# A change to a kernel

A Trainium2 kernel in raw Bass. Each change is traced through the code before it is run; then its result is given, and at the end why.

## The inputs

From the reference program:

~~~python
D_MODEL = 1024
BATCH = 1
SEQ = 512
DEPTH = 2
NORM_EPS = 1e-6
D_FF = 2816
FFN_RES_SCALE = 0.5
REL_BUCKETS = 32
REL_MAX_DIST = 128
GDN_HEADS = 4
GDN_DK = 128
GDN_DV = 128
GDN_CONV = 4
GDN_CHUNK = 64
NSA_HEADS = 8
NSA_GROUPS = 2
NSA_DK = 96
NSA_DV = 64
CMP_LEN = 32
CMP_STRIDE = 16
CMP_HIDDEN = 256
SEL_LEN = 64
SEL_TOPK = 16
WINDOW = 512
Q_BLOCK = 128
GLA_HEADS = 4
GLA_DK = 64
GLA_DV = 128
GLA_RANK = 16
GLA_TAU = 16
GLA_CHUNK = 16
N_BRANCH = 3
MASK_VALUE = -1e30
D_IN = sum(width for _, width in IN_COLUMNS)
kernel_name = "hybrid_gdn_nsa_gla_macaron"
~~~

The reference program's inputs, by name, type and shape:

~~~text
x: float32 [1, 512, 1024]
rel_bias: float32 [32, 8]
ffn1_norm_pre: float32 [2, 1024]
ffn1_w_gate_up: float32 [2, 1024, 5632]
ffn1_w_down: float32 [2, 2816, 1024]
ffn1_norm_post: float32 [2, 1024]
mix_norm_pre: float32 [2, 1024]
w_in: float32 [2, 1024, 8432]
gdn_conv_w: float32 [2, 4, 1536]
gdn_a_log: float32 [2, 4]
gdn_dt_bias: float32 [2, 4]
gdn_norm_w: float32 [2, 128]
nsa_pe_k: float32 [2, 32, 96]
nsa_cmp_k_w1: float32 [2, 3072, 256]
nsa_cmp_k_w2: float32 [2, 256, 96]
nsa_pe_v: float32 [2, 32, 64]
nsa_cmp_v_w1: float32 [2, 2048, 256]
nsa_cmp_v_w2: float32 [2, 256, 64]
gla_gate_w: float32 [2, 16, 256]
gla_gate_b: float32 [2, 256]
gla_norm_w: float32 [2, 128]
w_branch_gdn: float32 [2, 512, 1024]
w_branch_nsa: float32 [2, 512, 1024]
w_branch_gla: float32 [2, 512, 1024]
w_out: float32 [2, 1024, 1024]
mix_norm_post: float32 [2, 1024]
ffn2_norm_pre: float32 [2, 1024]
ffn2_w_gate_up: float32 [2, 1024, 5632]
ffn2_w_down: float32 [2, 2816, 1024]
ffn2_norm_post: float32 [2, 1024]
~~~

## The kernel

This version passes the check below. Parts that the changes do not touch are left out, as marked.

~~~python
from contextlib import ExitStack
import concourse.bass as bass
from concourse import mybir
F32 = mybir.dt.float32
F32R = mybir.dt.float32r
ALU = mybir.AluOpType
ACT = mybir.ActivationFunctionType
AX = mybir.AxisListType.X
P = 128
D = 1024
S = 512
DEPTH = 2
FF = 2816
NT = S // P
KD = D // P
# ... lines 16 to 18 left out
GDN_H = 4
GDN_C = 64
NSA_H = 8
# ... lines 22 to 25 left out
NCMP = 31
CMP_LEN = 32
CMP_STRIDE = 16
# ... lines 29 to 37 left out
RLEN = 1024
WLEN = RLEN - P
PARAM_COLS = {}
_at = 0
for _name, _n in (("ffn1_pre", KD), ("mix_pre", KD), ("ffn2_pre", KD), ("conv", 48), ("gdn_norm", 1),
# ... lines 43 to 55 left out
def sbuf(nc, name, shape, dtype):
    return nc.sbuf_tensor(f"{name}_{nc.next_id()}", shape, dtype)
def phase(nc, names):
    return {n: nc.alloc_semaphore(name=f"{n}_{nc.next_id()}") for n in names}
def retire(nc, sems):
    nums = sorted(s.num for s in sems.values())
    first = nums[0]
    for a, b in zip(nums, nums[1:] + [None]):
        if b != a + 1:
            nc.sync.sem_clear(range(first, a + 1))
            first = b
# ... lines 67 to 69 left out
def load(nc, out, in_):
    s = phase(nc, ["load"])
# ... lines 72 to 83 left out
    e.matmul(out, w_hi, m_hi, start=start, stop=False, skip_group_check=True)
    e.matmul(out, w_lo, m_hi, start=False, stop=False, skip_group_check=True)
    return e.matmul(out, w_hi, m_lo, start=False, stop=stop, skip_group_check=True)
HALF = 4
STREAM = []
FIRST_JOB = {}
def _stream():
    column = lambda kind, n: [(kind, n, i) for i in range(2)]
    gate = lambda b, chunk: [("gate", (b, chunk), i) for i in range(2)]
    merge = lambda b, chunk: gate(b, chunk) + [("branch", (b, chunk), 0)]
    heads = [j for half in range(4) for j in
             [x for c in range(3) for x in column("gla", 3 * half + c)] + merge(0, half)]
    for name, jobs in (("gdn_prepare", [x for c in range(3) for x in gate(2, c)]),
                       ("gdn", [x for n in range(NSA_CHUNKS) for x in column("nsa", n)]),
                       ("gdn_out", gate(2, 3)),
                       ("compress", [x for c in range(4, KD) for x in merge(0, c)]),
                       ("heads", heads),
                       ("gla_prepare", [x for c in range(4, KD) for x in gate(2, c)]),
                       ("gla", [x for c in range(KD) for x in merge(1, c)]),
                       ("last", [("branch", (2, c), 0) for c in range(KD)])):
        FIRST_JOB[name] = len(STREAM)
        STREAM.extend(jobs)
_stream()
# ... lines 107 to 118 stand in the diff
        for job in jobs:
            self.sum_of.append(n)
            n += job[5]
        self.branches = [n for n, x in enumerate(sums) if x[0] == "branch"]
        self.stores = [n for n, x in enumerate(sums) if x[0] in ("store", "tanh")]
    def width(self, j):
        return HALF * (self.jobs[j][0] if j < self.n else P)
    def load(self, e, j):
        w = self.width(j)
        if j - 1 - self.split > 0:
            e.wait_ge(self.s["b_lo"], j - 1 - self.split)
        e.dma_start(self.raw[:, j % 2, 0:w], self.src(j)[:, 0:w]).then_inc(self.s[f"b_raw{j % 2}"], 16)
    def loads(self, e):
        for j in range(self.loaded, self.n + 2):
            self.load(e, j)
        self.loads_done(e)
    def loads_done(self, e):
        slot = (self.n + 1) % 2
        if n := (self.n + 1) // 2 + 1 - self.loaded // 2:
            e.wait_ge(self.s[f"b_raw{slot}"], 16 * n)
    def hi(self, e, j):
        n = self.width(j)
        if j >= self.loaded:
            e.wait_ge(self.s[f"b_raw{j % 2}"], 16 * (j // 2 + 1 - self.loaded // 2))
        if j >= 2:
            e.wait_ge(self.s["b_acc"], j - 1)
        e.copy(self.hi_[:, j % 2, 0:n], self.raw[:, j % 2, 0:n]).then_inc(self.s["b_hi"], 1)
    def lo(self, e, j):
        n = self.width(j)
        e.wait_ge(self.s["b_hi"], j + 1 - self.split)
        e.tensor_tensor(self.lo_[:, j % 2, 0:n], self.raw[:, j % 2, 0:n], self.hi_[:, j % 2, 0:n].bitcast(F32),
                        ALU.subtract).then_inc(self.s["b_lo"], 1)
    def bank(self, n):
        return self.banks[n % len(self.banks)]
    def mm(self, e, j, part=None):
        w, m_hi, m_lo, k0, first, last = self.jobs[j]
        if j >= self.split and part != 1:
            e.wait_ge(self.s["b_lo"], j + 1 - self.split)
        m = self.sum_of[j]
        if first and m >= len(self.banks) and part != 1:
            self._read(e, m - len(self.banks))
        for k in range(HALF // 2 if part == 1 else 0, HALF // 2 if part == 0 else HALF):
            ins = mm3(e, self.bank(m)[0:w, :], self.hi_[:, j % 2, k * w:(k + 1) * w], self.lo_[:, j % 2, k * w:(k + 1) * w],
                      m_hi[:, k0 + k, :], m_lo[:, k0 + k, :], first and k == 0, last and k == HALF - 1)
        if part != 0:
            ins.then_inc(self.s["b_acc"], 1)
# ... lines 165 to 171 left out
    def out(self, e, n):
        kind, dst = self.sums[n]
        if kind == "branch":
            return
        self._sum_ready(e, n)
        if kind == "gate":
            done = [b for b in self.branches if b < n]
            if done:
                e.wait_ge(self.s["b_pr"], len(done))
            e.activation(self.sg[:, :], self.bank(n)[:, :], ACT.Tanh, scale=0.5).then_inc(self.s["b_out"], 1)
        else:
            i = self.stores.index(n)
            if i >= 2:
                e.wait_ge(self.s[f"b_st{i % 2}"], 16 * (i // 2))
            w = dst.shape[0]
            if kind == "tanh":
                e.activation(self.stage[0:w, i % 2, :], self.bank(n)[0:w, :], ACT.Tanh, scale=0.5).then_inc(self.s["b_out"], 1)
            else:
                e.copy(self.stage[0:w, i % 2, :], self.bank(n)[0:w, :]).then_inc(self.s["b_out"], 1)
            self._read(e, n)
            e.dma_start(dst, self.stage[0:w, i % 2, :]).then_inc(self.s[f"b_st{i % 2}"], 16)
    def product(self, e, n):
        i = self.branches.index(n)
        first, chunk = self.sums[n][1]
# ... lines 196 to 198 left out
        if first:
            out = self.merged[:, bass.ds(chunk, 1), :].rearrange("p a n -> p (a n)")
        elif i:
# ... lines 202 to 204 left out
    def add(self, e, n):
        i = self.branches.index(n)
        first, chunk = self.sums[n][1]
        if first:
# ... lines 209 to 216 left out
def column_jobs(w, h_hi, h_lo):
    return [(w, h_hi, h_lo, i * HALF, i == 0, i == 1) for i in range(2)]
def merge_jobs(h_hi, h_lo, o_hi, o_lo, chunk, first):
    jobs = column_jobs(P, h_hi, h_lo) + [(P, o_hi, o_lo, 0, True, True)]
    return jobs, [("gate", None), ("branch", (first, chunk))]
def norm_transpose(nc, C, w_pre, h_hi, h_lo, raw, first):
    s = phase(nc, ["xn0", "xn1", "tr", "hi", "first0", "first1"])
    x, ps, rstd = C["x"], C["ps"], C["rstd"]
    with ExitStack() as ctx:
        xn = ctx.enter_context(sbuf(nc, "nt_xn", [P, NT, D], F32))
        with nc.Block() as block:
            @block.sync
            def _(e):
                load_first(e, s, raw, first)
            @block.scalar
            def _(e):
                for t in range(NT):
                    for half in range(2):
                        e.wait_ge(s["tr"], 2 * t + half + 1)
                        for b in range(4):
                            k = 4 * half + b
                            ins = e.mul(h_hi[:, k, t * P:(t + 1) * P], ps[2 * t + half][:, b * P:(b + 1) * P], w_pre[:, k:k + 1])
# ... lines 239 to 244 left out
            def _(e):
                for t in range(0, NT, 2):
                    e.tensor_scalar(xn[:, t, :], x[:, t, :], rstd[:, t:t + 1], None, ALU.mult).then_inc(s["xn0"], 1)
                for t in range(NT):
                    for half in range(2):
                        e.wait_ge(s["hi"], 2 * t + half + 1)
                        for b in range(4):
                            k = 4 * half + b
                            e.scalar_tensor_tensor(out=h_lo[:, k, t * P:(t + 1) * P], in0=ps[2 * t + half][:, b * P:(b + 1) * P],
                                                   scalar=w_pre[:, k:k + 1], in1=h_hi[:, k, t * P:(t + 1) * P].bitcast(F32),
# ... lines 255 to 267 left out
def load_first(e, s, raw, first):
    for u in range(2):
        n = first[u].shape[-1]
        e.dma_start(raw[:, u, 0:n], first[u]).then_inc(s[f"first{u}"], 16)
    for u in range(2):
        e.wait_ge(s[f"first{u}"], 16)
def weight_buffers(nc, ctx):
    hi = ctx.enter_context(sbuf(nc, "w_hi", [P, 2, D], F32R))
    lo = ctx.enter_context(sbuf(nc, "w_lo", [P, 2, D], F32R))
    return hi, lo
def ffn_gate_up(nc, C, l, raw, w_gu, h_hi, h_lo, a_hi, a_lo, first):
    s = phase(nc, ["raw0", "raw1", "hi0", "hi1", "lo0", "lo1", "acc0", "acc1", "silu", "act", "ahi", "alo", "first0", "first1"])
    ps = C["ps"]
    with ExitStack() as ctx:
        hi, lo = weight_buffers(nc, ctx)
        sg = ctx.enter_context(sbuf(nc, "sg", [P, S], F32))
        a32 = ctx.enter_context(sbuf(nc, "a32", [P, S], F32))
        RAW, HI, LO, ACC = ([s[n + "0"], s[n + "1"]] for n in ("raw", "hi", "lo", "acc"))
        FREE = [s["silu"], s["act"]]
        with nc.Block() as block:
            @block.sync
            def _(e):
                for u in range(2):
                    e.sem_inc(RAW[u], 16)
                with e.Fori(1, KF) as it:
                    for u in range(2):
                        e.wait_ge(LO[u], it + 1)
                        e.dma_start(raw[:, u, :], w_gu[l, it, u]).then_inc(RAW[u], 16)
                for u in range(2):
                    e.wait_ge(LO[u], KF + 1)
                load_first(e, s, raw, first)
            @block.tensor
            def _(e):
                for u in range(2):
                    e.sem_inc(ACC[u], 1)
                with e.Fori(0, KF) as it:
                    for u in range(2):
# ... lines 305 to 307 left out
                        for k in range(KD):
                            ins = mm3(e, ps[u][:, :], hi[:, u, k * P:(k + 1) * P], lo[:, u, k * P:(k + 1) * P],
                                      h_hi[:, k, :], h_lo[:, k, :], k == 0, k == KD - 1)
                        ins.then_inc(ACC[u], 1)
            @block.scalar
            def _(e):
                def split_hi(it, u):
                    e.wait_ge(RAW[u], 16 * (it + 1))
                    e.wait_ge(ACC[u], it + 1)
                    e.copy(hi[:, u, :], raw[:, u, :]).then_inc(HI[u], 1)
                e.sem_inc(s["silu"], 1)
                def silu(it):
                    e.wait_ge(ACC[0], it + 2)
                    e.wait_ge(s["act"], it + 1)
                    e.activation(sg[:, :], ps[0][:, :], ACT.Silu).then_inc(s["silu"], 1)
# ... lines 323 to 327 left out
                with e.Fori(0, KF - 1) as it:
                    split_hi(it + 1, 0)
                    silu(it)
                    split_hi(it + 1, 1)
                    a_hi_copy(it)
                silu(KF - 1)
                a_hi_copy(KF - 1)
            @block.vector
            def _(e):
                for n in ("lo0", "lo1", "act", "alo"):
                    e.sem_inc(s[n], 1)
                def split_lo(it, u):
                    e.wait_ge(HI[u], it + 1)
                    e.tensor_tensor(lo[:, u, :], raw[:, u, :], hi[:, u, :].bitcast(F32), ALU.subtract).then_inc(LO[u], 1)
                def act(it):
                    e.wait_ge(ACC[1], it + 2)
                    e.wait_ge(s["silu"], it + 2)
# ... lines 345 to 359 left out
def contract(nc, C, l, raw, w_rows, kc, m_hi, m_lo, w_post, res):
    s = phase(nc, ["raw0", "raw1", "hi0", "hi1", "lo0", "lo1", "used0", "used1", "wp", "wpr", "y0", "y1", "tr", "sq", "ss",
                   "sqrt", "rstd", "t", "x0", "x1", "ssx", "rsx"])
    ps, x, rstd_x = C["ps"], C["x"], C["rstd"]
    pairs = kc // 2
    with ExitStack() as ctx:
        hi, lo = weight_buffers(nc, ctx)
# ... lines 367 to 373 left out
        RAW, HI, LO, USED = ([s[n + "0"], s[n + "1"]] for n in ("raw", "hi", "lo", "used"))
        with nc.Block() as block:
            @block.sync
            def _(e):
                for u in range(2):
                    e.sem_inc(RAW[u], 16)
                with e.Fori(1, pairs) as it:
                    for u in range(2):
                        e.wait_ge(LO[u], it + 1)
                        e.dma_start(raw[:, u, :], w_rows[l, it, u]).then_inc(RAW[u], 16)
# ... lines 384 to 390 left out
            def _(e):
                with e.Fori(0, pairs) as it:
                    for u in range(2):
                        e.wait_ge(RAW[u], 16 * (it + 1))
                        e.wait_ge(USED[u], it + 1)
                        e.copy(hi[:, u, :], raw[:, u, :]).then_inc(HI[u], 1)
# ... lines 397 to 400 left out
                def squares(t):
                    e.wait_ge(s["tr"], t + 1)
                    for half in range(2):
                        n = 2 * t + half
                        if n >= 2:
                            e.wait_ge(s["sq"], n - 1)
                        e.activation(junk[:, half, :], ps[n][:, :], ACT.Square, accum_out=ssq[:, t, half:half + 1]).then_inc(s["sq"], 1)
# ... lines 408 to 414 left out
                squares(0)
                for t in range(NT):
                    if t + 1 < NT:
                        squares(t + 1)
# ... lines 419 to 427 left out
            def _(e):
                e.sem_inc(LO[0], 1)
                e.sem_inc(LO[1], 1)
                with e.Fori(0, pairs) as it:
                    for u in range(2):
                        e.wait_ge(HI[u], it + 1)
                        e.tensor_tensor(lo[:, u, :], raw[:, u, :], hi[:, u, :].bitcast(F32), ALU.subtract).then_inc(LO[u], 1)
# ... lines 435 to 463 left out
            def _(e):
                e.sem_inc(USED[0], 1)
                e.sem_inc(USED[1], 1)
                def pair(it, first, last):
                    for u in range(2):
                        e.wait_ge(HI[u], it + 1)
                        e.wait_ge(LO[u], it + 2)
                        for c in range(KD):
                            ins = mm3(e, ps[c][:, :], hi[:, u, c * P:(c + 1) * P], lo[:, u, c * P:(c + 1) * P],
                                      m_hi[:, 2 * it + u, :], m_lo[:, 2 * it + u, :], first and u == 0, last and u == 1)
                        ins.then_inc(USED[u], 1)
                pair(0, True, False)
                with e.Fori(1, pairs - 1) as it:
                    pair(it, False, False)
                pair(pairs - 1, False, True)
                e.wait_ge(s["y0"], KD // 2)
                e.wait_ge(s["y1"], KD // 2)
                for t in range(NT):
                    for c in range(KD):
                        ins = e.transpose(ps[2 * t + c // 4][:, (c % 4) * P:(c % 4 + 1) * P], yT[:, c, t * P:(t + 1) * P], C["ident"])
                    ins.then_inc(s["tr"], 1)
    retire(nc, s)
def ffn(nc, C, l, w_pre, w_gu, w_down, w_post):
    with ExitStack() as outer:
        a_hi = outer.enter_context(sbuf(nc, "a_hi", [P, KF, S], F32R))
        a_lo = outer.enter_context(sbuf(nc, "a_lo", [P, KF, S], F32R))
        raw = raw_buffer(nc, outer)
        with ExitStack() as ctx:
            h_hi = ctx.enter_context(sbuf(nc, "h_hi", [P, KD, S], F32R))
            h_lo = ctx.enter_context(sbuf(nc, "h_lo", [P, KD, S], F32R))
# ... lines 494 to 501 stand in the diff
        RAW, HI, LO, ACC, FREE = ([s[n + "0"], s[n + "1"]] for n in ("raw", "hi", "lo", "acc", "free"))
        def over(e, n, body, first=0):
            if n - first == 1:
                body(first)
            elif n > first:
                with e.Fori(first, n) as it:
                    body(it)
        def starts():
            seen, out = [0, 0], []
            for iters, widths, _, _ in runs:
                out.append(tuple(seen))
                for u in range(len(widths)):
                    seen[u] += iters
            return out
        BASE = starts()
        with nc.Block() as block:
            @block.sync
            def _(e):
                for u in range(2):
                    e.sem_inc(RAW[u], 16)
                for run, ((iters, widths, src, _), base) in enumerate(zip(runs, BASE)):
                    def body(it):
                        for u, w in enumerate(widths):
# ... lines 525 to 530 stand in the diff
                    e.sem_inc(ACC[u], 1)
                for (iters, widths, _, _), base in zip(runs, BASE):
                    def body(it):
                        for u, w in enumerate(widths):
                            e.wait_ge(HI[u], it + (base[u] + 1))
                            e.wait_ge(LO[u], it + (base[u] + 2))
                            e.wait_ge(FREE[u], it + (base[u] + 1))
                            for k in range(KD):
                                ins = mm3(e, ps[u][0:w, :], hi[:, u, k * w:(k + 1) * w], lo[:, u, k * w:(k + 1) * w],
                                          h_hi[:, k, :], h_lo[:, k, :], k == 0, k == KD - 1)
                            ins.then_inc(ACC[u], 1)
                    over(e, iters, body)
            @block.scalar
            def _(e):
                e.sem_inc(FREE[0], 1)
                for (iters, widths, _, dst), base in zip(runs, BASE):
                    def split_hi(it, u):
                        n = KD * widths[u]
                        e.wait_ge(RAW[u], 16 * it + 16 * (base[u] + 1))
                        e.wait_ge(ACC[u], it + (base[u] + 1))
                        e.copy(hi[:, u, 0:n], raw[:, u, 0:n]).then_inc(HI[u], 1)
                    def out0(it):
                        e.wait_ge(ACC[0], it + (base[0] + 2))
                        e.copy(dst(it, 0), ps[0][0:widths[0], :]).then_inc(FREE[0], 1)
# ... lines 555 to 564 left out
            def _(e):
# ... lines 566 to 568 left out
                for (iters, widths, _, dst), base in zip(runs, BASE):
                    def split_lo(it, u):
                        n = KD * widths[u]
                        e.wait_ge(HI[u], it + (base[u] + 1))
                        e.tensor_tensor(lo[:, u, 0:n], raw[:, u, 0:n], hi[:, u, 0:n].bitcast(F32), ALU.subtract).then_inc(LO[u], 1)
# ... lines 574 to 587 left out
def merge_last(nc, C, l, w_stream, gla_gates, o_hi, o_lo, g_hi, g_lo, raw, first):
    s = phase(nc, Background.SEMS + ["tg0", "tg1", "ghi", "first0", "first1"])
    ps, merged = C["ps"], C["merged"]
    sums = [("branch", (False, c)) for c in range(KD)]
    bg = Background(C, s, w_stream, l, FIRST_JOB["last"], [(P, o_hi, o_lo, 0, True, True)] * KD, sums, [ps[0], ps[1]])
    with ExitStack() as ctx:
        tg = ctx.enter_context(sbuf(nc, "tanh_gate", [P, 2, KD // 2, S], F32))
        with nc.Block() as block:
            @block.sync
            def _(e):
# ... lines 598 to 601 left out
                load_first(e, s, raw, first)
            @block.gpsimd
            def _(e):
                bg.lo(e, 1)
                for c in range(KD):
                    if c + 2 <= bg.n:
                        bg.lo(e, c + 2)
                    bg.add(e, c)
            @block.tensor
            def _(e):
                for c in range(KD):
                    bg.mm(e, c)
# ... lines 614 to 643 left out
def gated_output(nc, C, o_raw, z, norm_w, o_hi, o_lo, stream, jobs, sums):
    s = phase(nc, Background.SEMS + ["sq", "ss", "ln", "rs", "silu", "a", "b", "hi"])
    ps = C["ps"]
    H = 4
    bg = Background(C, s, *stream, jobs, sums, [ps[4]])
    with ExitStack() as ctx:
# ... lines 650 to 652 left out
        with nc.Block() as block:
# ... lines 654 to 657 left out
            def _(e):
                for j in range(1, bg.n + 1):
                    bg.lo(e, j)
            @block.scalar
            def _(e):
                if jobs:
                    bg.hi(e, 1)
                e.activation(sz[:, :, :], z, ACT.Silu).then_inc(s["silu"], 1)
# ... lines 666 to 680 left out
            @block.tensor
            def _(e):
                if jobs:
                    bg.mm(e, 0)
                for h in range(H):
                    e.wait_ge(s["sq"], h + 1)
                    e.matmul(ps[h][:, :], C["ones"], sq[:, h, :], start=True, stop=True).then_inc(s["ss"], 1)
                if jobs:
                    bg.mm(e, 1)
            @block.vector
            def _(e):
                e.wait_ge(s["silu"], 1)
                for h in range(H):
                    e.wait_ge(s["rs"], h + 1)
                    e.scalar_tensor_tensor(out=rs[:, h, :], in0=o_raw[:, h, :], scalar=norm_w, in1=rs[:, h, :],
                                           op0=ALU.mult, op1=ALU.mult).then_inc(s["a"], 1)
                    e.wait_ge(s["a"], h + 1)
                    e.tensor_tensor(sz[:, h, :], sz[:, h, :], rs[:, h, :], ALU.mult).then_inc(s["b"], 1)
                for h in range(H):
                    e.wait_ge(s["hi"], h + 1)
                    e.tensor_tensor(o_lo[:, h, :], sz[:, h, :], o_hi[:, h, :].bitcast(F32), ALU.subtract)
    retire(nc, s)
def gdn_prepare(nc, C, prm, pT, miscT, qkv, ba, beta, g, stream, jobs, sums):
# ... lines 704 to 712 stand in the diff
        ny = ctx.enter_context(sbuf(nc, "sp_ny", [P, NT, 4], F32))
        ea = ctx.enter_context(sbuf(nc, "exp_a_log", [P, 4], F32))
        eb = ctx.enter_context(sbuf(nc, "exp_b", [P, NT, 4], F32))
        w = prm["conv"]
        with nc.Block() as block:
            @block.sync
            def _(e):
                bg.loads(e)
# ... lines 721 to 736 stand in the diff
                e.wait_ge(s["ba"], 1)
                e.tensor_tensor(y[:, :, :], ba[:, :, 4:8], prm["dt_bias"].unsqueeze(1).to_broadcast([P, NT, 4]), ALU.add).then_inc(s["y"], 1)
                e.wait_ge(s["y"], 1)
                e.tensor_scalar(ny[:, :, :], y[:, :, :], -1.0, None, ALU.mult).then_inc(s["ny"], 1)
                e.wait_ge(s["ny"], 1)
                e.tensor_tensor(ny[:, :, :], ny[:, :, :], y[:, :, :], ALU.min).then_inc(s["my"], 1)
                conv(0)
                conv(1)
                e.wait_ge(s["eb"], 1)
# ... lines 746 to 752 stand in the diff
                e.wait_ge(s["sp"], 1)
                e.wait_ge(s["ea"], 1)
                e.scalar_tensor_tensor(out=g[:, :, :], in0=y[:, :, :], scalar=-1.0, in1=ea[:, :].unsqueeze(1).to_broadcast([P, NT, 4]),
                                       op0=ALU.mult, op1=ALU.mult)
                for c in range(2 * GDN_H):
# ... lines 758 to 770 stand in the diff
                e.activation(ea[:, :], prm["a_log"], ACT.Exp).then_inc(s["ea"], 1)
                e.wait_ge(s["ba"], 1)
                e.activation(eb[:, :, :], ba[:, :, 0:4], ACT.Exp, scale=-1.0).then_inc(s["eb"], 1)
                e.wait_ge(s["my"], 1)
                e.activation(ny[:, :, :], ny[:, :, :], ACT.Exp).then_inc(s["ex"], 1)
                bg.hi(e, 0)
# ... lines 777 to 783 stand in the diff
                for c in range(4):
# ... lines 785 to 795 stand in the diff
            @block.gpsimd
            def _(e):
                bg.lo(e, 0)
                bg.lo(e, 1)
                for c in range(2 * GDN_H):
                    e.wait_ge(s["silu"], c + 1)
# ... lines 802 to 809 stand in the diff
                    ins = e.transpose(ps[7][:, t * P:t * P + 80], miscT[:, t * P:(t + 1) * P], C["ident"][0:80, 0:80])
                ins.then_inc(s["tr"], 1)
                def squares(c):
                    e.wait_ge(s["sq"], c + 1)
                    if c >= 4:
                        e.wait_ge(s["ln"], c - 3)
# ... lines 816 to 826 stand in the diff
                   "kk", "kq", "dtm", "at", "L0", "bbeta", "trk", "trv", "kde", "ken", "vb", "lv", "b1t", "T", "U", "q", "qs",
                   "uq", "wu", "u", "wt", "vs", "vn", "o", "st", "S", "os"] + Background.SEMS)
    ps = C["ps"]
    bg = Background(C, s, *stream, jobs, sums, [ps[6], ps[7]])
    H = GDN_H
    HB = lambda ap: ap.rearrange("p (h c) -> p h c", h=H)
    cols = bass.ts(t, P)
    (qt, kt, vt, gb, DT, DN, EG, L, AT, B, Tm, U, Q, u, wT, kd, vb, kbe, qd, vn, St, sm) = (
        W[n] for n in ("qt", "kt", "vt", "gb", "DT", "DN", "EG", "L", "AT", "B", "Tm", "U", "Q", "u", "wT", "kd", "vb",
                       "kbe", "qd", "vn", "St", "sm"))
    qkv, beta, g, o_raw = W["qkv"], W["beta"], W["g"], W["o_raw"]
    gc, ekd, egc, beg, bt, gt = (sm[:, i, :] for i in range(6))
    lvl = lambda n: C["lvl"][:, n * P:(n + 1) * P].unsqueeze(1).to_broadcast([P, H, P])
    bc = lambda ap: ap.unsqueeze(1).to_broadcast([P, H, P])
    NL = 6
    with nc.Block() as block:
        @block.sync
        def _(e):
            bg.loads(e)
        @block.gpsimd
        def _(e):
            bg.lo(e, 1)
            e.wait_ge(s["L0"], H)
            for n in range(NL):
                e.tensor_tensor(B[:, n, :, :], L[:, :, :], lvl(n), ALU.mult).then_inc(s["lv"], 1)
                bg.lo(e, n + 2)
            for j in range(NL + 2, bg.n + 1):
                bg.lo(e, j)
# ... lines 855 to 918 left out
        def _(e):
            e.copy(kt[:, :, :], qkv[:, H:2 * H, cols]).then_inc(s["kt"], 1)
            bg.hi(e, 1)
            e.copy(qt[:, :, :], qkv[:, 0:H, cols]).then_inc(s["qt"], 1)
            e.wait_ge(s["gcb"], 1)
            e.activation(EG[:, :, :], HB(ps[1][:, :]), ACT.Exp).then_inc(s["eg"], 1)
            e.copy(vt[:, :, :], qkv[:, 2 * H:3 * H, cols]).then_inc(s["vt"], 1)
# ... lines 926 to 947 left out
        def _(e):
            bg.mm(e, 0, 0)
# ... lines 950 to 956 left out
            bg.mm(e, 0, 1)
# ... lines 958 to 972 left out
            bg.mm(e, 1)
# ... lines 974 to 978 left out
            bg.mm(e, 2)
            for n in range(1, NL):
# ... lines 981 to 986 left out
                bg.mm(e, n + 2, 0)
# ... lines 988 to 997 left out
                bg.mm(e, n + 2, 1)
# ... lines 999 to 1007 left out
            bg.mm(e, NL + 2, 0)
# ... lines 1009 to 1011 left out
            for c in range(2):
                rows = slice(c * GDN_C, (c + 1) * GDN_C)
                if c:
                    bg.mm(e, NL + 3, 0)
# ... lines 1016 to 1019 left out
                bg.mm(e, NL + 2 + c, 1)
# ... lines 1021 to 1023 left out
                    e.matmul(out, St[:, h, :], qd[:, h, rows], start=True, stop=False)
                    ins = e.matmul(out, vn[rows, h, :], AT[rows, h, rows], start=False, stop=True)
                ins.then_inc(s["o"], 1)
                for h in range(H):
                    ins = e.matmul(HB(ps[0][:, :])[:, h, :], kd[rows, h, :], vn[rows, h, :], start=True, stop=True)
                ins.then_inc(s["st"], 1)
    retire(nc, s)
def gdn(nc, C, prm, l, wd, h_hi, h_lo, miscT, ba, o_hi, o_lo, nsa_rows, gla_gates):
    H = GDN_H
    with ExitStack() as ctx:
        sb = lambda n, shape: ctx.enter_context(sbuf(nc, n, shape, F32))
        z = sb("gdn_z", [P, H, S])
        qkv = sb("gdn_qkv", [P, 3 * H, S])
        beta = sb("gdn_beta", [P, NT, 4])
        g = sb("gdn_g", [P, NT, 4])
        o_raw = sb("gdn_o", [P, H, S])
        with ExitStack() as c2:
            pT = c2.enter_context(sbuf(nc, "gdn_pT", [P, 3 * H, 4 + S], F32))
            w_gdn = wd["w_gdn"]
            with ExitStack() as c3:
                raw = raw_buffer(nc, c3)
                norm_transpose(nc, C, prm["mix_pre"], h_hi, h_lo, raw, [w_gdn[l, u] for u in range(2)])
                zero(nc, pT[:, :, 0:4])
# ... lines 1047 to 1053 stand in the diff
                sums.append(("tanh", gla_gates[c]))
            gdn_prepare(nc, C, prm, pT, miscT, qkv, ba, beta, g, (wd["w_stream"], l, FIRST_JOB["gdn_prepare"]), jobs, sums)
        with ExitStack() as c2:
            W = {"qkv": qkv, "beta": beta, "g": g, "o_raw": o_raw}
            for k, n in enumerate(("qt", "kt", "vt", "gb", "DT", "DN", "EG", "L")):
                W[n] = C["merged"][:, k, :].rearrange("p (h c) -> p h c", h=H)
            for n in ("AT", "Tm", "U", "Q", "u", "wT", "kd", "vb", "kbe", "qd", "vn", "St"):
                W[n] = c2.enter_context(sbuf(nc, "gdn_" + n, [P, H, P], F32))
            W["B"] = c2.enter_context(sbuf(nc, "gdn_B", [P, 6, H, P], F32))
            W["sm"] = c2.enter_context(sbuf(nc, "gdn_sm", [P, 6, 4], F32))
            zero(nc, W["St"][:, :, :])
            with nc.Fori(0, NT) as t:
                jobs, sums = [], []
                per_tile = NSA_CHUNKS // NT
                for c in range(per_tile):
                    n = per_tile * t + c
                    jobs += column_jobs(NDK, h_hi, h_lo)
                    sums.append(("store", nsa_rows[bass.ds(n, 1)].rearrange("a p n -> (a p) n")))
                gdn_tile(nc, C, W, t, (wd["w_stream"], l, 2 * per_tile * t + FIRST_JOB["gdn"]), jobs, sums)
        gated_output(nc, C, o_raw, z[:, :, :], prm["gdn_norm"], o_hi, o_lo, (wd["w_stream"], l, FIRST_JOB["gdn_out"]),
                     column_jobs(P, h_hi, h_lo), [("tanh", gla_gates[3])])
def nsa_compress(nc, C, prm, l, wd, nsa_rows, early, miscT, gates, vnat, kcT, vc, stream, jobs, sums):
    kT, vT = early[:, 0:NSA_G, :], early[0:NDV, NSA_G:4 * NSA_G, :]
    s = phase(nc, Background.SEMS + ["early", "g0", "g1", "trg", "gate", "gate2", "tr0", "tr1", "v0", "v1", "xk", "xv", "wk0", "wk1", "wv0", "wv1", "usedk0",
                   "usedk1", "usedv0", "usedv1", "hk", "hv", "hid", "kc", "vc", "kcs"])
    ps = C["ps"]
    bg = Background(C, s, *stream, jobs, sums, [ps[6], ps[7]])
    LB = 8
    NB = CMP_LEN // LB
    with ExitStack() as ctx:
# ... lines 1084 to 1090 left out
        with nc.Block() as block:
            @block.sync
            def _(e):
# ... lines 1094 to 1097 left out
                for b in range(NB):
                    for w, wx, key in ((wk, "w_ck", "k"), (wv, "w_cv", "v")):
# ... lines 1100 to 1103 left out
                        e.dma_start(w[:, b % 2, :, :], wd[wx][l, :, b * LB:(b + 1) * LB, :]).then_inc(s[f"w{key}{b % 2}"], 16)
# ... lines 1105 to 1112 left out
            def _(e):
                bg.lo(e, 1)
                bg.lo(e, 2)
                for j in range(3, bg.n + 1):
                    bg.lo(e, j)
# ... lines 1118 to 1120 left out
            def _(e):
                bg.mm(e, 0)
                for t in range(NT):
                    ins = e.transpose(ps[7][:, t * P:t * P + 80], miscT[:, t * P:(t + 1) * P], C["ident"][0:80, 0:80])
                ins.then_inc(s["trg"], 1)
                bg.mm(e, 1)
# ... lines 1127 to 1135 left out
                bg.mm(e, 2)
                e.wait_ge(s["xk"], NSA_G)
                e.wait_ge(s["xv"], NSA_G)
                for b in range(NB):
# ... lines 1140 to 1146 left out
                    bg.mm(e, 2 * b + 3)
# ... lines 1148 to 1154 left out
                    bg.mm(e, 2 * b + 4)
                bg.mm(e, 2 * NB + 3)
# ... lines 1157 to 1192 left out
            def _(e):
                def blocks(x, pe, out, sem):
                    for g in range(NSA_G):
                        for half in range(2):
                            pos = slice(half * CMP_STRIDE, (half + 1) * CMP_STRIDE)
                            src = x[:, g, half * CMP_STRIDE:half * CMP_STRIDE + NCMP * CMP_STRIDE]
                            ins = e.tensor_tensor(out[:, pos, g, :], src.rearrange("p (n j) -> p j n", j=CMP_STRIDE),
# ... lines 1200 to 1212 left out
def nsa_heads(nc, C, W, grp, stream, jobs, sums):
    s = phase(nc, Background.SEMS + ["q", "k0", "k1", "v", "vcs", "bias", "biasc", "gst", "sc", "scw", "scc", "lg", "lgw", "mx", "ex", "rc", "rg", "pn", "tr",
                   "pts", "ptc", "ptw", "o", "ohi", "olo"])
    ps = C["ps"]
    bg = Background(C, s, *stream, jobs, sums, [ps[2]])
# ... lines 1218 to 1225 left out
    with nc.Block() as block:
        @block.gpsimd
        def _(e):
            bg.lo(e, 1)
            e.tensor_copy(vs[:, :, :, :], vnat[:, :, bass.ds(grp, 1), :, :].rearrange("p b a t d -> p b (a t) d")).then_inc(s["v"], 1)
            e.tensor_copy(vcs[:, :], vc[:, bass.ds(grp, 1), :].rearrange("p a d -> p (a d)")).then_inc(s["vcs"], 1)
            for j in range(2, bg.n + 1):
                bg.lo(e, j)
# ... lines 1234 to 1249 left out
        def _(e):
# ... lines 1251 to 1268 left out
            def values(i):
# ... lines 1270 to 1283 left out
                bg.mm(e, i + 1, 1)
# ... lines 1285 to 1298 left out
            bg.mm(e, 0)
            scores(0)
            for i in range(len(items)):
                if i + 1 < len(items):
                    scores(i + 1)
                bg.mm(e, i + 1, 0)
                values(i)
            for j in range(len(items) + 1, len(jobs)):
                bg.mm(e, j)
# ... lines 1308 to 1404 left out
def nsa(nc, C, prm, l, wd, h_hi, h_lo, miscT, nsa_rows, gla_rows, bias, biasc, d_hi, d_lo, o_hi, o_lo):
    def merge(chunk):
        return merge_jobs(h_hi, h_lo, d_hi, d_lo, chunk, True)
    with ExitStack() as ctx:
        sb = lambda n, shape: ctx.enter_context(sbuf(nc, n, shape, F32))
        W = {"o_hi": o_hi, "o_lo": o_lo, "bias": bias, "biasc": biasc}
# ... lines 1411 to 1414 left out
        with ExitStack() as c2:
# ... lines 1416 to 1420 left out
            nsa_compress(nc, C, prm, l, wd, nsa_rows, early, miscT, gates, vnat, kcT, vc,
                         (wd["w_stream"], l, FIRST_JOB["compress"]), jobs, sums)
        with ExitStack() as c2:
# ... lines 1424 to 1428 left out
            with nc.Fori(0, NSA_G) as grp:
                jobs, sums = [], []
                for pr in range(2):
                    for c in range(3):
                        jobs += column_jobs(P, h_hi, h_lo)
# ... lines 1434 to 1436 left out
                nsa_heads(nc, C, W, grp, (wd["w_stream"], l, len(jobs) * grp + FIRST_JOB["heads"]), jobs, sums)
def gla_prepare(nc, C, prm, miscT, pT, q1, k1, qd, kd, ebc, gla_rows, stream, jobs, sums):
    s = phase(nc, Background.SEMS + ["lg", "x", "nx", "m", "ex", "ln", "ls", "cs", "d", "e", "pT"])
    ps = C["ps"]
    bg = Background(C, s, *stream, jobs, sums, ps[2:6])
    NC_ = S // GLA_C
    with ExitStack() as ctx:
# ... lines 1444 to 1447 left out
        with nc.Block() as block:
            @block.tensor
            def _(e):
                for c in range(2):
                    ins = e.matmul(ps[c][:, :], prm["gla_w"][64:80, c * P:(c + 1) * P], miscT[64:80, :], start=True, stop=True)
                ins.then_inc(s["lg"], 1)
                for j in range(bg.n):
                    bg.mm(e, j)
# ... lines 1456 to 1464 left out
            def _(e):
                for j in range(1, bg.n + 1):
                    bg.lo(e, j)
# ... lines 1468 to 1527 left out
def gla_tile(nc, C, W, t, stream, jobs, sums):
    s = phase(nc, Background.SEMS + ["k1", "kd", "vt", "qd", "eb", "trk", "trv", "kn", "vn", "at", "ats", "kv", "S", "o", "carry", "os", "q1"])
    ps = C["ps"]
# ... lines 1531 to 1534 left out
    bg = Background(C, s, *stream, jobs, sums, [ps[7], ps[1]])
# ... lines 1536 to 1538 left out
    with nc.Block() as block:
# ... lines 1540 to 1543 left out
        def _(e):
            for j in range(1, 6):
                bg.lo(e, j)
            bg.add(e, bg.branches[0])
            bg.lo(e, 6)
# ... lines 1549 to 1594 left out
        def _(e):
            bg.mm(e, 0)
# ... lines 1597 to 1609 left out
            bg.mm(e, 1)
# ... lines 1611 to 1619 left out
            for j in range(2, 5):
                bg.mm(e, j)
# ... lines 1622 to 1624 left out
            for h in range(H):
# ... lines 1626 to 1631 left out
                if h == 1:
                    bg.mm(e, 5)
            ins.then_inc(s["o"], 1)
    retire(nc, s)
def gla(nc, C, prm, l, wd, h_hi, h_lo, miscT, gla_rows, gla_gates, n_hi, n_lo, o_hi, o_lo):
    with ExitStack() as ctx:
        sb = lambda n, shape: ctx.enter_context(sbuf(nc, n, shape, F32))
        W = {}
        pT = W["pT"] = sb("gla_pT", [P, 12, S])
        o_raw = W["o_raw"] = sb("gla_o", [P, GLA_H, S])
        with ExitStack() as c2:
# ... lines 1643 to 1645 left out
            for c in range(4, KD):
                jobs += column_jobs(P, h_hi, h_lo)
                sums.append(("tanh", gla_gates[c]))
            gla_prepare(nc, C, prm, miscT, pT, W["q1"], W["k1"], W["qd"], W["kd"], W["ebc"], gla_rows,
                        (wd["w_stream"], l, FIRST_JOB["gla_prepare"]), jobs, sums)
# ... lines 1651 to 1654 left out
            with nc.Fori(0, NT) as t:
                jobs, sums = [], []
                for c in range(2):
                    chunk = 2 * t + c
                    j, m = merge_jobs(h_hi, h_lo, n_hi, n_lo, chunk, False)
                    jobs, sums = jobs + j, sums + m
                gla_tile(nc, C, W, t, (wd["w_stream"], l, len(jobs) * t + FIRST_JOB["gla"]), jobs, sums)
        gated_output(nc, C, o_raw, pT[:, 8:12, :], prm["gla_norm"], o_hi, o_lo, (wd["w_stream"], l, FIRST_JOB["last"]), [], [])
def start(nc, C, cst, consts, x_in, rel_bias, one_hot, scratch, bias_dram, biasc_dram):
    s = phase(nc, ["tb", "mask", "oh", "row", "rows", "st", "ld", "flip", "out", "x", "c", "ssq", "sqrt", "st_bias", "st_biasc"])
    ps, x, rstd = C["ps"], C["x"], C["rstd"]
    with ExitStack() as ctx:
# ... lines 1667 to 1675 left out
        with nc.Block() as block:
            @block.sync
            def _(e):
# ... lines 1679 to 1684 left out
                src = bass.AP(scratch.tensor, 0, [[1, P], [RLEN, NSA_H], [1, WLEN]])
                e.dma_start(wt[:, :, :], src).then_inc(s["ld"], 16)
# ... lines 1687 to 1716 left out
            def _(e):
# ... lines 1718 to 1724 left out
                for h in range(NSA_H):
# ... lines 1726 to 1728 left out
                    src = wt[:, h, CMP_LEN - 1:CMP_LEN - 1 + NT * P]
# ... lines 1730 to 1735 left out
def trunk(nc, x_in, rel_bias, consts, one_hot, params, wd, out, scratch):
    with ExitStack() as ctx:
# ... lines 1738 to 1747 left out
        ps = [ctx.enter_context(nc.psum_tensor(f"ps{i}", [P, S], F32)) for i in range(8)]
        C = {n: cst[:, a:b] for n, (a, b) in CONST_COLS.items()}
        C["x"], C["ps"], C["rstd"] = x, ps, rstd_x
        start(nc, C, cst, consts, x_in, rel_bias, one_hot, scratch, bias, biasc)
        with nc.Fori(0, DEPTH) as l:
            s = phase(nc, ["p"])
# ... lines 1754 to 1760 left out
            ffn(nc, C, l, prm["ffn1_pre"], wd["w_gu1"], wd["w_down1"], wd["post1"])
            with ExitStack() as cm:
                merged = cm.enter_context(sbuf(nc, "merged", [P, KD, S], F32))
                with ExitStack() as ch:
                    h_hi = ch.enter_context(sbuf(nc, "m_h_hi", [P, KD, S], F32R))
                    h_lo = ch.enter_context(sbuf(nc, "m_h_lo", [P, KD, S], F32R))
                    miscT = ch.enter_context(sbuf(nc, "miscT", [80, S], F32))
# ... lines 1768 to 1774 left out
                    gdn(nc, C, prm, l, wd, h_hi, h_lo, miscT, ba, o_hi, o_lo, nsa_rows, gla_gates)
                    with ExitStack() as cb:
                        n_hi = cb.enter_context(sbuf(nc, "n_hi", [P, 4, S], F32R))
                        n_lo = cb.enter_context(sbuf(nc, "n_lo", [P, 4, S], F32R))
                        nsa(nc, C, prm, l, wd, h_hi, h_lo, miscT, nsa_rows, gla_rows, bias, biasc, o_hi, o_lo, n_hi, n_lo)
                        gla(nc, C, prm, l, wd, h_hi, h_lo, miscT, gla_rows, gla_gates, n_hi, n_lo, o_hi, o_lo)
                    raw = raw_buffer(nc, ch)
                    merge_last(nc, C, l, wd["w_stream"], gla_gates, o_hi, o_lo, h_hi, h_lo, raw, [wd["w_out"][l, 0, u] for u in range(2)])
                    contract(nc, C, l, raw, wd["w_out"], KD, h_hi, h_lo, wd["mix_post"], 1.0)
            ffn(nc, C, l, prm["ffn2_pre"], wd["w_gu2"], wd["w_down2"], wd["post2"])
        s = phase(nc, ["out"])
# ... lines 1786 to 1821 left out
def kernel(**inputs):
# ... lines 1823 to 1860 left out
    arrays["w_misc"] = tiles(misc, 80)[:, 0]
# ... lines 1862 to 1864 left out
    arrays["w_stream"] = np.zeros((L, STREAM_N, P, HALF * P), np.float32)
    for j, (kind, n, part) in enumerate(STREAM):
        w = streamed[kind][:, n] if kind in ("nsa", "gla") else streamed[kind, n[0]][:, n[1]]
        cols = HALF * (NDK if kind == "nsa" else P)
        arrays["w_stream"][:, j, :, 0:cols] = w[:, :, part * cols:(part + 1) * cols]
# ... lines 1870 to 1872 left out
    def put(name, v, rows=slice(0, P)):
        lo, hi = PARAM_COLS[name]
        prm[:, rows, lo:hi] = v
    for name, key in (("ffn1_pre", "ffn1_norm_pre"), ("mix_pre", "mix_norm_pre"), ("ffn2_pre", "ffn2_norm_pre")):
        put(name, a[key].reshape(L, KD, P).transpose(0, 2, 1))
    put("conv", a["gdn_conv_w"].reshape(L, 4, 12, P).transpose(0, 3, 1, 2).reshape(L, P, 48))
# ... lines 1879 to 1893 left out
    scratch = nc.dram_tensor("bias_rows", (NSA_H, RLEN), F32, kind="Internal").ap()
    trunk(nc, t["x"], t["rel_bias"], t["consts"], t["one_hot"], t["params"], t, out, scratch)
    return run(nc, [arrays], core_ids=[0]).results[0]["out"]
~~~

## The check

Each version is built for the chip and then run in the instruction-level simulator with its race detector on. The run must end, and the outputs must be finite and agree with the reference within bounds. A version can fail by a data race, a semaphore race, a deadlock, NaN or inf, wrong values, a read of memory that it has not written, or a refusal by the build. The simulator fills memory that was never written with NaN and refuses most reads of bytes that still belong to an earlier tile.

## Change 1, to the kernel above

~~~diff
--- before.py
+++ after.py
@@ -107,12 +107,12 @@
 STREAM_N = len(STREAM) + 2
 class Background:
     SEMS = ["b_raw0", "b_raw1", "b_hi", "b_lo", "b_acc", "b_out", "b_pr", "b_add", "b_st0", "b_st1"]
-    def __init__(self, C, s, w_stream, l, first_job, jobs, sums, banks, started=True):
+    def __init__(self, C, s, w_stream, l, first_job, jobs, sums, banks, started=(2, 1)):
         self.C, self.s, self.jobs, self.sums, self.banks = C, s, jobs, sums, banks
         self.src = lambda j: w_stream[l, first_job + j]
         self.n = len(jobs)
         assert self.n % 2 == 0
-        self.loaded, self.split = (2, 1) if started else (0, 0)
+        self.loaded, self.split = started
         self.raw, self.hi_, self.lo_, self.stage, self.sg, self.pr = C["bg"]
         self.merged = C["merged"]
         self.sum_of, n = [], 0
@@ -494,8 +494,8 @@
             norm_transpose(nc, C, w_pre, h_hi, h_lo, raw, [w_gu[l, 0, u] for u in range(2)])
             ffn_gate_up(nc, C, l, raw, w_gu, h_hi, h_lo, a_hi, a_lo, [w_down[l, 0, u] for u in range(2)])
         contract(nc, C, l, raw, w_down, KF, a_hi, a_lo, w_post, 0.5)
-def project(nc, C, raw, h_hi, h_lo, runs):
-    s = phase(nc, ["raw0", "raw1", "hi0", "hi1", "lo0", "lo1", "acc0", "acc1", "free0", "free1"])
+def project(nc, C, raw, h_hi, h_lo, runs, first):
+    s = phase(nc, ["raw0", "raw1", "hi0", "hi1", "lo0", "lo1", "acc0", "acc1", "free0", "free1", "first0", "first1"])
     ps = C["ps"]
     with ExitStack() as ctx:
         hi, lo = weight_buffers(nc, ctx)
@@ -525,6 +525,7 @@
                             e.wait_ge(LO[u], it + (base[u] + 1))
                             e.dma_start(raw[:, u, 0:KD * w], src(it, u)).then_inc(RAW[u], 16)
                     over(e, iters, body, first=1 if run == 0 else 0)
+                load_first(e, s, C["bg"][0], first)
             @block.tensor
             def _(e):
                 for u in range(2):
@@ -704,9 +705,9 @@
     s = phase(nc, Background.SEMS + ["conv", "silu", "sq", "ss", "ln", "rs", "tr", "ba", "y", "ny", "my", "ex", "lg", "eb", "ea", "b1", "sp"])
     ps = C["ps"]
     QKV = 3 * GDN_H
-    bg = Background(C, s, *stream, jobs, sums, [ps[4], ps[5], ps[6]], started=False)
+    bg = Background(C, s, *stream, jobs, sums, [ps[4], ps[5], ps[6]], started=(2, 0))
     with ExitStack() as ctx:
-        cv = ctx.enter_context(sbuf(nc, "cv", [P, 2, S], F32))
+        cv = ctx.enter_context(sbuf(nc, "cv", [P, 3, S], F32))
         sq = ctx.enter_context(sbuf(nc, "l2_sq", [P, 4, S], F32))
         rs = ctx.enter_context(sbuf(nc, "l2_rs", [P, 2 * GDN_H, S], F32))
         y = ctx.enter_context(sbuf(nc, "sp_y", [P, NT, 4], F32))
@@ -721,16 +722,16 @@
             @block.vector
             def _(e):
                 def conv(c):
-                    if c >= 2:
-                        e.wait_ge(s["silu"], c - 1)
+                    if c >= 3:
+                        e.wait_ge(s["silu"], c - 2)
                     for n, j in enumerate(range(3, -1, -1)):
                         src = pT[:, c, 1 + j:1 + j + S]
                         wj = w[:, j * QKV + c:j * QKV + c + 1]
                         if n == 0:
-                            e.tensor_scalar(cv[:, c % 2, :], src, wj, None, ALU.mult).then_inc(s["conv"], 1)
+                            e.tensor_scalar(cv[:, c % 3, :], src, wj, None, ALU.mult).then_inc(s["conv"], 1)
                         else:
                             e.wait_ge(s["conv"], 4 * c + n)
-                            e.scalar_tensor_tensor(out=cv[:, c % 2, :], in0=src, scalar=wj, in1=cv[:, c % 2, :],
+                            e.scalar_tensor_tensor(out=cv[:, c % 3, :], in0=src, scalar=wj, in1=cv[:, c % 3, :],
                                                    op0=ALU.mult, op1=ALU.add).then_inc(s["conv"], 1)
                 e.wait_ge(s["tr"], 1)
                 e.tensor_copy(ba[:, :, :], ps[7][:, :].rearrange("p (t c) -> p t c", t=NT)[:, :, 0:80]).then_inc(s["ba"], 1)
@@ -746,7 +747,7 @@
                 e.tensor_scalar(eb[:, :, :], eb[:, :, :], 1.0, None, ALU.add).then_inc(s["b1"], 1)
                 e.wait_ge(s["b1"], 1)
                 e.reciprocal(beta[:, :, :], eb[:, :, :])
-                for c in range(2, 10):
+                for c in range(2, 11):
                     conv(c)
                 e.wait_ge(s["lg"], 1)
                 e.scalar_tensor_tensor(out=y[:, :, :], in0=y[:, :, :], scalar=0.0, in1=ny[:, :, :], op0=ALU.max, op1=ALU.add).then_inc(s["sp"], 1)
@@ -758,13 +759,12 @@
                     e.wait_ge(s["rs"], c + 1)
                     e.scalar_tensor_tensor(out=qkv[:, c, :], in0=qkv[:, c, :], scalar=(P ** -0.5 if c < GDN_H else 1.0),
                                            in1=rs[:, c, :], op0=ALU.mult, op1=ALU.mult).then_inc(s["sp"], 1)
-                for c in range(10, QKV):
-                    conv(c)
+                conv(11)
             @block.scalar
             def _(e):
                 def silu(c):
                     e.wait_ge(s["conv"], 4 * (c + 1))
-                    e.activation(qkv[:, c, :], cv[:, c % 2, :], ACT.Silu).then_inc(s["silu"], 1)
+                    e.activation(qkv[:, c, :], cv[:, c % 3, :], ACT.Silu).then_inc(s["silu"], 1)
                 def log_norm(c):
                     e.wait_ge(s["ss"], c + 1)
                     e.activation(rs[:, c, :], ps[c % 4][:, :], ACT.Ln, bias=C["eps"]).then_inc(s["ln"], 1)
@@ -777,7 +777,7 @@
                 bg.hi(e, 1)
                 for c in range(2 * GDN_H):
                     silu(c)
-                    if c + 2 <= bg.n:
+                    if c + 2 < bg.n:
                         bg.hi(e, c + 2)
                 e.wait_ge(s["ex"], 1)
                 e.activation(ny[:, :, :], ny[:, :, :], ACT.Ln, bias=C["one"]).then_inc(s["lg"], 1)
@@ -785,11 +785,13 @@
                     log_norm(c)
                 for c in range(4, 2 * GDN_H):
                     log_norm(c)
+                bg.out(e, 0)
+                bg.out(e, 1)
                 for c in range(2 * GDN_H):
                     e.wait_ge(s["ln"], c + 1)
                     e.activation(rs[:, c, :], rs[:, c, :], ACT.Exp, scale=-0.5).then_inc(s["rs"], 1)
-                for n in range(len(sums)):
-                    bg.out(e, n)
+                bg.out(e, 2)
+                bg.hi(e, bg.n)
                 for c in range(2 * GDN_H, QKV):
                     silu(c)
                 bg.stored(e)
@@ -802,8 +804,9 @@
                     if c >= 4:
                         e.wait_ge(s["ss"], c - 3)
                     e.tensor_tensor(sq[:, c % 4, :], qkv[:, c, :], qkv[:, c, :], ALU.mult).then_inc(s["sq"], 1)
-                    if c + 2 <= bg.n:
+                    if c + 2 < bg.n:
                         bg.lo(e, c + 2)
+                bg.lo(e, bg.n)
             @block.tensor
             def _(e):
                 for t in range(NT):
@@ -816,11 +819,12 @@
                     e.matmul(ps[c % 4][:, :], C["ones"], sq[:, c % 4, :], start=True, stop=True).then_inc(s["ss"], 1)
                 bg.mm(e, 0)
                 bg.mm(e, 1)
-                for c in range(4):
+                for c in range(2 * GDN_H):
                     squares(c)
-                    bg.mm(e, c + 2)
-                for c in range(4, 2 * GDN_H):
-                    squares(c)
+                    if c < 2:
+                        bg.mm(e, c + 2)
+                    elif c >= 4:
+                        bg.mm(e, c // 2 + 2, c % 2)
     retire(nc, s)
 def gdn_tile(nc, C, W, t, stream, jobs, sums):
     s = phase(nc, ["qt", "kt", "vt", "gb", "gcb", "gc", "gcs", "dt0", "dt1", "dn0", "dn1", "eg", "egc", "ekd", "kd0", "qd",
@@ -1047,7 +1051,8 @@
                 project(nc, C, raw, h_hi, h_lo, [
                     (6, (P, P), lambda it, u: w_gdn[l, 2 * it + u], lambda it, u: pT[:, 2 * it + u, 4:4 + S]),
                     (2, (P, P), lambda it, u: w_gdn[l, 2 * it + (12 + u)], lambda it, u: z[:, 2 * it + u, :]),
-                    (1, (80,), lambda it, u: wd["w_misc"][l], lambda it, u: miscT[:, :])])
+                    (1, (80,), lambda it, u: wd["w_misc"][l], lambda it, u: miscT[:, :])],
+                    [wd["w_stream"][l, FIRST_JOB["gdn_prepare"] + u] for u in range(2)])
             jobs, sums = [], []
             for c in range(3):
                 jobs += column_jobs(P, h_hi, h_lo)
~~~

### Trace

1. The hunks, in order:
   - `Background.__init__`: `started` becomes the pair `(loaded, split)`, default `(2, 1)`.
   - `project`: a parameter `first`, semaphores `first0` and `first1`, and on sync at the end `load_first(e, s, C["bg"][0], first)`.
   - `gdn_prepare`: `started=(2, 0)`, and `cv` grows from 2 to 3 slots (+2 KiB per partition).
   - Vector: `conv` uses `c % 3` and waits for `silu` one later. Trips 2..10 run early and `conv(11)` runs last.
   - Scalar: `silu` reads `c % 3`, the loop issues `hi` only for `c + 2 < bg.n`, `out` 0 and 1 move before the Exp loop, and `out` 2 then `hi(bg.n)` follow it.
   - GpSimd: the loop's `lo` is cut in the same way, and `lo(bg.n)` comes last.
   - Tensor: jobs 2 and 3 follow squares 0 and 1. Jobs 4 and 5 are cut in halves over squares 4..7 (banks `ps[6]` and 0..3).
   - `gdn`: passes the two stream tiles.

2. Other users of `started`. The printed constructions in `merge_last`, `gated_output`, `gdn_tile`, `nsa_compress`, `nsa_heads`, `gla_prepare` and `gla_tile` pass nothing, so they get `(2, 1)`, the old `started=True` value. This closes.

3. Preload in `project`. Is the destination live, and are the shapes right? `arrays["w_stream"]` is `(L, STREAM_N, P, HALF * P)`, so `first[u].shape[-1]` is 512, and `raw[:, u, 0:512]` is the same range that `load` writes with `w = HALF * P`. `FIRST_JOB["gdn_prepare"]` is 0, and the tiles passed are 0 and 1, those that `src(0)` and `src(1)` would name. The allocation of `C["bg"]` is in left-out lines, but the printed `gdn` never sets it and every construction reads it, so it exists before `gdn` starts. `over` has its own `first` parameter, and the call `first=1 if run == 0 else 0` is a keyword, so the outer list reaches `load_first` intact.

4. Does anything still touch those bytes? `project`'s own weights go through another `raw`. The last `Background` before it, in `merge_last`, belongs to a closed block, with the ffn blocks and `norm_transpose` after it. `load_first` waits for 16 on each of two separate semaphores. The Trainium skill's DMA page says that only the full 16 means all the data has landed, and that one semaphore per in-flight buffer is needed; both hold. `hi(0)` and `hi(1)` skip their raw wait because `j >= self.loaded` is false, and the waits in `load_first` before the block ends cover them.

5. Raw counts with n = 6, loaded 2, split 0.
   - Sync issues j = 2..7. `load(2)` waits for `b_lo` 1, which is `lo(0)`, the last reader of slot 0. `load(3)` waits for 2, `load(6)` for 5 (`lo(4)`), and `load(7)` for 6 (`lo(5)`).
   - `hi(2)` waits for `b_raw0` 16·(1+1−1) = 16, `hi(3)` for `b_raw1` 16, and `hi(6)` for 16·(3+1−1) = 48, after loads 2, 4 and 6.
   - `loads_done`: slot 1, 7//2+1−1 = 3, so 48, after loads 3, 5 and 7.
   
   Can `hi(2)`'s wait be met by load 4? Load 4 waits for `b_lo` 3, hence `lo(2)`, hence `hi(2)`. This closes.

6. Split counts. `lo(0)` waits for `b_hi` 1 and `lo(6)` for 7; scalar makes `hi` 0..1, 2..5 and then 6, seven in all. GpSimd makes `lo` 0, 1, 2..5 and 6. `mm(0)` waits for `b_lo` 1 since `j >= self.split` holds, and `mm(5)` for 6. The next phase, at `(2, 1)`, expects job 0 already split in slot 0 and job 1 raw in slot 1. These are jobs 6 and 7, so the hand-over is kept.

7. `conv` slots. `conv(2)` writes new slot 2 with no wait, and its first operation writes before any reads it. `conv(3)` reuses slot 0 and waits for `silu` 1, which is `silu(0)`. `conv(6)` waits for 4. `conv(10)` reuses slot 1, last read by `silu(7)`, and waits for 8. `conv(11)` reuses slot 2, last read by `silu(8)`, and waits for 9. In-place steps wait for `conv` 4c+n, reaching 47 before the last; `silu(11)` waits for 48. All three steps of a chain are therefore semaphore-ordered.

8. Does `conv(10)` before `wait_ge(s["lg"], 1)` close a cycle? It needs eight `silu`, and scalar's first loop issues all eight before `lg`. That loop needs only `conv` up to 32 and `hi` 2..5. `conv(11)` needs `silu(8)`, which scalar issues after the Exp loop, `out(2)` and `hi(6)`; none waits on vector work after `conv(10)`. Vector's loop needs `rs`, made before that. No cycle so far.

9. Tensor against scalar in the first loop. `hi(2)` needs `b_acc` 1, `hi(3)` needs 2. `hi(4)` after `silu(2)` needs 3: `mm(2)` follows `squares(0)`, which needs `sq` 1 from `silu(0)`, and `lo(2)` follows that on GpSimd. `hi(5)` after `silu(3)` needs `b_acc` 4: `mm(3)` follows `squares(1)`, whose `sq` 2 and `lo(3)` need only `silu(1)` and `hi(3)`. Had `hi(6)` stayed at c = 4 it would need `mm(4)`, now behind `squares(4)` and `ln` 1, while scalar had not reached `log_norm`. The cut `c + 2 < bg.n` removes exactly that wait.

10. Second half. `sq(4)` waits for `ss` 1 and `sq(7)` for 4, given by squares 0..3 without any `ln`. `log_norm` 0..3 need `ss` 1..4. `squares(4)` needs `ln` 1, then `mm(4, 0)` needs `b_lo` 5 from `lo(4)`, issued after `sq(2)`. `squares(5)`, `mm(4, 1)`, `squares(6)`, `mm(5, 0)`, `squares(7)` and `mm(5, 1)` follow; `lo(5)` came after `sq(3)`. `log_norm(4..7)` thus finish.

11. Halves and banks. For c = 4, 5, 6, 7, `c // 2 + 2` is 4, 4, 5, 5 and `c % 2` is 0, 1, 0, 1: each half runs once. Part 0 of job 4 carries the start at k = 0, part 1 of job 5 the stop at k = 3, and `b_acc` rises only on part 1. Could a square's start clear the open sum? The Trainium skill's PSUM page limits that clear to the bank written; squares 5..7 write `ps[1]` to `ps[3]` and the sum sits in `ps[6]`. Sum indices 0..2 are below three banks, so no `_read` wait applies.

12. Output order. `out(0)` and `out(1)` need jobs 0..3, finished long before. `out(2)` needs `b_acc` 6 and `b_st0` 16 from `out(0)`'s store, so stage slot 0 is free. `_sum_ready` and `_read` are in left-out lines, unchanged. `hi(6)` needs `b_acc` 5, covering both halves of `mm(4)`, the last readers of `hi_` and `lo_` slot 0; `lo(6)` is ordered behind it by `b_hi` 7.

13. Space. `cv` costs 2,048 more bytes per partition. The constant, parameter and `C["bg"]` widths are left out, so a total cannot be formed. The visible tensors here (`x`, `merged`, `h_hi`, `h_lo`, `qkv`, `pT`, `rs` and the rest) make this a full phase. Two more semaphores in `project` are small beside `gdn_tile`'s phase.

14. Weighing. The riskiest new access is `hi(0)`/`hi(1)` reading raw tiles with no wait of their own, closed by `e.wait_ge(s[f"first{u}"], 16)` in `load_first`. The deferred `hi(6)` is closed by its place after `mm(4)` can finish. No fault appears in order, counts or values. What remains is the unseen SBUF total. The forecast is a pass.

Verdict before the run: it passes the check (chance of passing: 88 in 100).

### Result

The version passed the check.

## Why change 1 passed

A near version deadlocked:

~~~text
DeadlockException: Deadlock detected!
simulate(): machine quiescent with 23 timeline(s) still parked — deadlock:
  core 0 I-1964: parked on SemWait { wait: SyncWait { sync_type: semaphore, id: 191, ant_name: Some("rs_1798"), wait_mode: sem_ge_imm, wait_value: Some(1), wait_reg: None }, receive_overhead_ns: 7 }
  core 0 I-2037: parked on SemWait { wait: SyncWait { sync_type: semaphore, id: 189, ant_name: Some("ss_1796"), wait_mode: sem_ge_imm, wait_value: Some(6), wait_reg: None }, receive_overhead_ns: 8 }
[cut]
~~~

From that version to this one:

~~~diff
--- before.py
+++ after.py
@@ -805,6 +805,7 @@
                         e.wait_ge(s["ss"], c - 3)
                     e.tensor_tensor(sq[:, c % 4, :], qkv[:, c, :], qkv[:, c, :], ALU.mult).then_inc(s["sq"], 1)
-                    if c + 2 <= bg.n:
+                    if c + 2 < bg.n:
                         bg.lo(e, c + 2)
+                bg.lo(e, bg.n)
             @block.tensor
             def _(e):
~~~

The easiest place to break was the last background job, 6, whose hi and lo parts sit on different queues. Scalar now runs `bg.hi(e, bg.n)` only after all `log_norm` calls and the Exp loop. `lo(6)` waits for `b_hi` 7, so GpSimd must not meet it before its squares are done. The cut `if c + 2 < bg.n:` stops the loop at `lo(5)`, and `bg.lo(e, bg.n)` comes after square 7.

The near version kept `<=` on GpSimd. At c = 4 it issued the fifth square and then `lo(6)`, which waits for `hi(6)`. Squares 5 to 7 stood behind it, so `ss` stopped at 5. The message shows a wait for `ss` 6, which is `log_norm(5)`, and one for `rs` 1, vector's first wait on the Exp loop. `hi(6)` is behind both the `log_norm` calls and the Exp loop on scalar, so the cycle closes. The GpSimd wait is not in the printed part of the message, but only these lines give `ss` 5 and no 6.

The rule is from the code: an engine's queue does not pass its own blocked wait, so a `lo` may not stand before the squares that its `hi` needs. The Trainium skill's PSUM page calls the GpSimd queue strict FIFO.

On a chip. No chip run of this version is shown, and a pass in the simulator leaves that open.

The trace in hindsight. The forecast was right. Steps 9 to 12 decided it: scalar's `hi(6)` and tensor's halves are traced in order. The weak point is coverage: step 9 tests the cut only on scalar, and step 6 merely lists GpSimd's "0, 1, 2..5 and 6". Step 10 lets squares 4 to 7 run without stating that no `lo(6)` stands between them, the one arrangement the near version shows to be fatal. Step 3 (allocation of `C["bg"]`), step 12 (`_sum_ready`, `_read`) and step 13 (the space total) rested on left-out lines, and "a full phase" was a guess. The pass settles the space doubt for the build.

To carry over. When one engine's half of a paired job is moved later, check the partner engine's place for that same job: its wait must not stand before work that the moved half depends on.
